# A change to a kernel

A Trainium2 kernel in Tile. Each change is traced through the code before it is run; then its result is given, and at the end why.

## The inputs

From the reference program:

~~~python
D_MODEL = 1024
BATCH = 1
SEQ = 1024
DEPTH = 1
CHUNK = 64
GLA_HEADS = 4
GLA_DK = D_MODEL // 2 // GLA_HEADS
GLA_DV = D_MODEL // GLA_HEADS
GLA_QK = GLA_HEADS * GLA_DK
GLA_V = GLA_HEADS * GLA_DV
GLA_GATE_RANK = 16
GLA_TAU = 16.0
SGU_GROUPS = 4
SGU_BLOCK = 128
SGU_WIDTH = D_MODEL
SGU_DG = SGU_WIDTH // SGU_GROUPS
D_FF = -(-8 * D_MODEL // (3 * 256)) * 256
EPS = 1e-6
IN_SPLITS = (GLA_QK, GLA_QK, GLA_V, GLA_V, GLA_GATE_RANK,
             SGU_WIDTH, SGU_WIDTH, D_MODEL, D_MODEL)
D_IN = int(sum(IN_SPLITS))
IN_OFFSETS = tuple(int(o) for o in np.cumsum(IN_SPLITS)[:-1])
kernel_name = "hybrid_gla_sgu_swiglu_sandwich"
_drawn_inputs = setup_inputs
def setup_inputs(seed: int = 0) -> dict:
    key = jax.random.key(seed)
    ks = jax.random.split(key, 20)
    L = DEPTH
    nrm = jax.random.normal
    def gain(k, shape):
        return 1.0 + 0.05 * nrm(k, shape, jnp.float32)
    return {
        "x": nrm(ks[0], (BATCH, SEQ, D_MODEL), jnp.float32),
        "norm_pre_mix": gain(ks[1], (L, D_MODEL)),
        "w_in": nrm(ks[2], (L, D_MODEL, D_IN), jnp.float32) * D_MODEL ** -0.5,
        "w_gate_up": nrm(ks[3], (L, GLA_GATE_RANK, GLA_QK), jnp.float32) * GLA_GATE_RANK ** -0.5,
        "b_gate": 0.01 * nrm(ks[4], (L, GLA_QK), jnp.float32),
        "gla_norm": gain(ks[5], (L, GLA_HEADS, GLA_DV)),
        "sgu_ln_g": gain(ks[6], (L, SGU_GROUPS, SGU_DG)),
        "sgu_ln_b": 0.02 * nrm(ks[7], (L, SGU_GROUPS, SGU_DG), jnp.float32),
        "w_spatial": nrm(ks[8], (L, SGU_GROUPS, SGU_BLOCK, SGU_BLOCK), jnp.float32) * SGU_BLOCK ** -0.5,
        "b_spatial": 1.0 + 0.02 * nrm(ks[9], (L, SGU_GROUPS, SGU_BLOCK), jnp.float32),
        "w_branch_gla": nrm(ks[10], (L, GLA_V, D_MODEL), jnp.float32) * GLA_V ** -0.5,
        "w_branch_sgu": nrm(ks[11], (L, SGU_WIDTH, D_MODEL), jnp.float32) * SGU_WIDTH ** -0.5,
        "w_out": nrm(ks[12], (L, D_MODEL, D_MODEL), jnp.float32) * D_MODEL ** -0.5,
        "norm_post_mix": gain(ks[13], (L, D_MODEL)),
        "norm_pre_ffn": gain(ks[14], (L, D_MODEL)),
        "w_ffn_in": nrm(ks[15], (L, D_MODEL, 2 * D_FF), jnp.float32) * D_MODEL ** -0.5,
        "w_ffn_out": nrm(ks[16], (L, D_FF, D_MODEL), jnp.float32) * D_FF ** -0.5,
        "norm_post_ffn": gain(ks[17], (L, D_MODEL)),
    }
def setup_inputs(seed=0):
    import zlib
    import numpy as np
    out = dict(_drawn_inputs(seed))
    spreads = {}
    factors = {}
    for name, (base, spread) in spreads.items():
        noise = np.random.default_rng([zlib.crc32(name.encode()), seed]).standard_normal(out[name].shape)
        drawn = base * np.exp(spread * noise) if base else spread * noise
        out[name] = __import__('jax').numpy.asarray(drawn.astype(out[name].dtype))
    for name, factor in factors.items():
        out[name] = (out[name] * factor).astype(out[name].dtype)
    return out
~~~

## The kernel

This version passes the check below. Parts that the changes do not touch are left out, as marked.

~~~python
from contextlib import ExitStack
import concourse.bass as bass
import concourse.tile as tile
from concourse import mybir
from concourse.masks import make_identity
from concourse._compat import with_exitstack
F32 = mybir.dt.float32
F32R = mybir.dt.float32r
AF = mybir.ActivationFunctionType
ALU = mybir.AluOpType
PSUM = bass.MemoryType.PSUM
DRAM = bass.MemoryType.DRAM
P = 128
D = 1024
S = 1024
KT = D // P
NT = S // P
HEADS = 4
DK = 128
DV = 256
DFF = 2816
NF = DFF // P
EPS = 1e-6
OQ, OK, OV, OR, OA, OU, OSV, OG1, OG2 = 0, 512, 1024, 2048, 3072, 3088, 4112, 5136, 6160
@with_exitstack
def hybrid_block(ctx, tc, I, out):
    nc = tc.nc
    x = I["x"][0]
    w_in = I["w_in"][0]
    cst = ctx.enter_context(tc.tile_pool(name="cst", bufs=1))
    pa = ctx.enter_context(tc.tile_pool(name="pa", bufs=14))
    pw = ctx.enter_context(tc.tile_pool(name="pw", bufs=4))
    pr = ctx.enter_context(tc.tile_pool(name="pr", bufs=4))
    pl = ctx.enter_context(tc.tile_pool(name="pl", bufs=2))
    px = ctx.enter_context(tc.tile_pool(name="px", bufs=11))
    py = ctx.enter_context(tc.tile_pool(name="py", bufs=2))
    pst = ctx.enter_context(tc.tile_pool(name="pst", bufs=3))
    pm = ctx.enter_context(tc.tile_pool(name="pm", bufs=8))
    ps = ctx.enter_context(tc.tile_pool(name="ps", bufs=4, space=PSUM))
    pt = ctx.enter_context(tc.tile_pool(name="pt", bufs=4, space=PSUM))
    pd = ctx.enter_context(tc.tile_pool(name="pd", bufs=1, space=DRAM))
    def dram(name, shape):
        return pd.tile(shape, F32, tag=name, name=name)
# ... lines 44 to 47 left out
    g2_d = dram("g2_d", [KT, P, S])
    yg_d = dram("yg_d", [KT, P, S])
    ys_d = dram("ys_d", [KT, P, S])
    m_d = dram("m_d", [KT, P, S])
    x1_d = dram("x1_d", [NT, P, D])
    f_d = dram("f_d", [2, NF, P, 512])
    def big(dt, name):
        return pa.tile([P, 4, 512], dt, tag="A", name=name)
    def slot(name, shape=(P, 1024), dt=F32):
        return px.tile(list(shape), dt, tag="X", name=name)
    def load(name, src, shape=(P, 1024)):
        t = pl.tile(list(shape), F32, tag="L", name=name)
        nc.sync.dma_start(out=t, in_=src)
        return t
    def bank(name):
        return ps.tile([P, 512], F32, tag="mm", name=name)
    def tbank(name):
        return pt.tile([P, 512], F32, tag="tp", name=name)
    def small(name, shape):
        return pm.tile(shape, F32, tag="m", name=name)
    def split(hi, lo, src):
        nc.scalar.activation(hi, src, AF.Copy)
        nc.vector.tensor_tensor(out=lo, in0=src, in1=hi, op=ALU.subtract)
    def by4(t):
        return t.rearrange("p (a b) -> p a b", a=4)
    def gain(name):
        return load(f"gain_{name}", I[name][0][None, :].broadcast_to([P, 1024]))
    mhalf = cst.tile([P, 8], F32, name="mhalf")
    nc.gpsimd.memset(mhalf, -0.5)
    ident = cst.tile([P, P], F32, name="ident")
    make_identity(nc, ident)
    def power(rs):
        nc.gpsimd.tensor_tensor(out=rs, in0=rs, in1=mhalf[:, : rs.shape[-1]], op=ALU.pow)
    def rsqrt_mean(ss, n, name):
        rs = small(f"rs_{name}", [P, ss.shape[-1]])
        nc.vector.tensor_scalar(out=rs, in0=ss, scalar1=1.0 / n, scalar2=EPS, op0=ALU.mult, op1=ALU.add)
        power(rs)
        return rs
    def prod3(acc, lh, ll, rh, rl, first, last, onto=False):
        nc.tensor.matmul(acc, lhsT=lh, rhs=rh, start=first, stop=False, skip_group_check=onto)
        nc.tensor.matmul(acc, lhsT=lh, rhs=rl, start=False, stop=False, skip_group_check=onto)
        nc.tensor.matmul(acc, lhsT=ll, rhs=rh, start=False, stop=last, skip_group_check=onto)
    class Background:
        def __init__(self):
            self.tasks = []
        def add(self, gen):
            self.tasks.append(gen)
            return gen
        def step(self, n):
            while n > 0 and self.tasks:
                try:
                    next(self.tasks[0])
                    n -= 1
                except StopIteration:
                    self.tasks.pop(0)
        def need(self, gen):
            while any(t is gen for t in self.tasks):
                self.step(1)
        def drain(self):
            while self.tasks:
                self.step(1)
    bg = Background()
    class Operands:
        def __init__(self, name):
            self.name = name
            self.raw = {}
            self.hl = {}
        def quad(self, r, c):
            if (r, c) not in self.raw:
                self.raw[r, c] = big(F32, f"{self.name}raw{r}{c}")
            return self.raw[r, c]
        def put(self, m, src, cols):
            if m not in self.hl:
                self.hl[m] = (big(F32R, f"{self.name}h{m}"), big(F32R, f"{self.name}l{m}"))
            hi, lo = self.hl[m]
            split(hi[:, :, cols], lo[:, :, cols], src)
        def tile(self, row, tt):
            r = tt // 4
            cols = slice((tt % 4) * P, (tt % 4) * P + P)
            for c in range(2):
                b = tbank(f"tp_{self.name}{tt}{c}")
                for j in range(4):
                    nc.tensor.transpose(b[:, j * P : (j + 1) * P], row[:, (c * 4 + j) * P : (c * 4 + j + 1) * P], ident)
                nc.scalar.activation(self.quad(r, c)[:, :, cols], by4(b), AF.Copy)
        def sum(self, m, x, y, op, cols, eng):
            t = py.tile([P, 4, P], F32, tag="Y", name=f"{self.name}s{m}")
            eng.tensor_tensor(out=t, in0=x[:, :, cols], in1=y[:, :, cols], op=op)
            self.put(m, t, cols)
        def second(self, tt):
            cols = slice((tt % 4) * P, (tt % 4) * P + P)
            self.put(4, self.raw[1, 1][:, :, cols], cols)
            self.sum(2, self.raw[1, 0], self.raw[1, 1], ALU.add, cols, nc.vector)
        def first(self, tt):
            cols = slice((tt % 4) * P, (tt % 4) * P + P)
            a11, a12, a22 = self.raw[0, 0], self.raw[0, 1], self.raw[1, 1]
            self.put(3, a11[:, :, cols], cols)
            self.sum(5, a11, a12, ALU.add, cols, nc.vector)
            self.sum(1, a11, a22, ALU.add, cols, nc.gpsimd)
        def rest(self):
            a11, a12, a21, a22 = self.raw[0, 0], self.raw[0, 1], self.raw[1, 0], self.raw[1, 1]
            s7 = [slot(f"{self.name}s7{i}", (P, 2, 512)) for i in range(2)]
            nc.gpsimd.tensor_tensor(out=a21, in0=a21, in1=a11, op=ALU.subtract)
            for i in range(2):
                two = slice(2 * i, 2 * i + 2)
                nc.vector.tensor_tensor(out=s7[i], in0=a12[:, two], in1=a22[:, two], op=ALU.subtract)
            hi, lo = big(F32R, f"{self.name}h6"), big(F32R, f"{self.name}l6")
            self.hl[6] = (hi, lo)
            for i in range(2):
                two = slice(2 * i, 2 * i + 2)
                split(hi[:, two], lo[:, two], a21[:, two])
            hi, lo = big(F32R, f"{self.name}h7"), big(F32R, f"{self.name}l7")
            self.hl[7] = (hi, lo)
            for i in range(2):
                two = slice(2 * i, 2 * i + 2)
                split(hi[:, two], lo[:, two], s7[i])
            self.raw = {}
    ORDER = (4, 2, 3, 5, 1, 6, 7)
    class Pair:
        def __init__(self, name, W, c0, c1, done):
            self.name, self.W, self.c0, self.c1, self.done = name, W, c0, c1, done
            self.w = {}
            self.raw = None
            self.park = {}
            self.out = [None, None]
        def fetch(self):
            self.raw = []
            for k in range(2):
                t = pr.tile([P, 4, 256], F32, tag="raw", name=f"raw_{self.name}{k}")
                rows = self.W[k * 512 : (k + 1) * 512, :].rearrange("(k p) c -> p k c", p=P)
                if self.c1 == self.c0 + P:
                    nc.sync.dma_start(out=t, in_=rows[:, :, self.c0 : self.c0 + 256])
                else:
                    nc.sync.dma_start(out=t[:, :, 0:P], in_=rows[:, :, self.c0 : self.c0 + P])
                    nc.sync.dma_start(out=t[:, :, P:256], in_=rows[:, :, self.c1 : self.c1 + P])
                self.raw.append(t)
        def prepare(self, m):
            a, b = self.raw
            w11, w12, w21, w22 = a[:, :, 0:P], a[:, :, P:256], b[:, :, 0:P], b[:, :, P:256]
            ops = {2: (w11,), 5: (w22,), 4: (w21, w11, ALU.subtract), 3: (w12, w22, ALU.subtract),
                   1: (w11, w22, ALU.add), 6: (w11, w12, ALU.add), 7: (w21, w22, ALU.add)}[m]
            src = ops[0]
            if len(ops) == 3:
                src = py.tile([P, 4, P], F32, tag="Y", name=f"wsum_{self.name}{m}")
                nc.vector.tensor_tensor(out=src, in0=ops[0], in1=ops[1], op=ops[2])
            w = pw.tile([P, 2, 4, P], F32R, tag="w", name=f"w_{self.name}{m}")
            split(w[:, 0], w[:, 1], src)
            self.w[m] = w
        def product(self, m, A):
            hi, lo = A.hl[m]
            w = self.w.pop(m)
            base = {6: 3, 7: 1}.get(m)
            acc = self.park[base, "bank"] if base else bank(f"{self.name}_m{m}")
            for k in range(4):
                prod3(acc, w[:, 0, k], w[:, 1, k], hi[:, k], lo[:, k], base is None and k == 0, k == 3, base is not None)
            self.collect(m, acc)
        def collect(self, m, acc):
            pk = self.park
            T1, T2 = slice(0, 512), slice(512, 1024)
            def emit(col, half, in0, in1):
                if self.out[col] is None:
                    self.out[col] = slot(f"{self.name}_o{col}")
                o = self.out[col][:, T2 if half else T1]
                nc.vector.tensor_tensor(out=o, in0=in0, in1=in1, op=ALU.add)
                self.done(self, col, half, o)
# ... lines 212 to 219 left out
            elif m == 5:
                pk["b"] = slot(f"{self.name}_pb", (P, 2, 512))
                nc.scalar.activation(pk["b"][:, 0], acc, AF.Copy)
                emit(1, 0, pk[3, "bank"], pk["b"][:, 0])
                nc.vector.tensor_tensor(out=pk["a"][:, 0], in0=pk["a"][:, 0], in1=pk["b"][:, 0], op=ALU.subtract)
            elif m == 1:
                pk[1, "bank"] = acc
                nc.scalar.activation(pk["b"][:, 1], acc, AF.Copy)
                nc.vector.tensor_tensor(out=pk["b"][:, 1], in0=pk["b"][:, 1], in1=pk["a"][:, 1], op=ALU.subtract)
            elif m == 6:
                emit(1, 1, acc, pk["b"][:, 1])
            elif m == 7:
                emit(0, 0, acc, pk["a"][:, 0])
                self.park = None
    LEAD = 2
    class Stream:
        def __init__(self, pairs, A, twin):
            self.A = A
            self.todo = []
            if twin:
                a, b = pairs[:2]
                for g in ((4, 2), (3, 5)):
                    self.todo += [(p, m) for p in (a, b) for m in g]
                self.todo += [(p, m) for m in (1, 6, 7) for p in (a, b)]
                pairs = pairs[2:]
            for p in pairs:
                self.todo += [(p, m) for m in ORDER]
            self.order = []
            for p, _ in self.todo:
                if p not in self.order:
                    self.order.append(p)
            self.at = 0
            self.ready = 0
            self.fetched = 0
        def fetch(self, n):
            while self.fetched < min(n, len(self.order)):
                self.order[self.fetched].fetch()
                self.fetched += 1
        def prepare(self, n):
            while self.ready < min(n, len(self.todo)):
                p, m = self.todo[self.ready]
                self.fetch(self.order.index(p) + 1)
                p.prepare(m)
                self.ready += 1
        def run(self, n=None, fill=0):
            end = len(self.todo) if n is None else min(len(self.todo), self.at + n)
            while self.at < end:
                p, m = self.todo[self.at]
                self.prepare(self.at + 1 + LEAD)
                self.fetch(self.order.index(p) + 2)
                p.product(m, self.A)
                self.at += 1
                bg.step(fill)
    ones = cst.tile([P, 1], F32, name="ones")
    nc.vector.memset(ones, 1.0)
    zero = cst.tile([P, 1], F32, name="zero")
    nc.vector.memset(zero, 0.0)
    later = cst.tile([P, P], F32, name="later")
# ... lines 278 to 282 left out
    laterr = cst.tile([P, P], F32R, name="laterr")
    nc.vector.tensor_copy(laterr, later)
    chunks = cst.tile([P, 2], F32, name="chunks")
    nc.vector.memset(chunks, 0.0)
    nc.vector.memset(chunks[0:64, 0:1], 1.0 / 16)
    nc.vector.memset(chunks[64:128, 1:2], 1.0 / 16)
    decay = cst.tile([P, HEADS, NT * 2], F32, name="decay")
    vecs = cst.tile([P, 24], F32, name="vecs")
    ln_g, ln_b, gn = vecs[:, 0:8], vecs[:, 8:16], vecs[:, 16:24]
    A = Operands("a")
    g_pre = slot("g_pre")
    nc.sync.dma_start(out=g_pre, in_=I["norm_pre_mix"][0:1, :].broadcast_to([P, D]))
    def norm_tile(tt):
        xt = load(f"x_{tt}", x[tt * P : (tt + 1) * P, :])
        a = slot(f"a_{tt}")
        ss = small(f"ss_{tt}", [P, 1])
        nc.scalar.activation(a, xt, AF.Square, accum_out=ss)
        rs = rsqrt_mean(ss, D, f"a{tt}")
        nc.vector.scalar_tensor_tensor(out=a, in0=xt, scalar=rs, in1=g_pre, op0=ALU.mult, op1=ALU.mult)
        A.tile(a, tt)
    def store(dst, t):
        nc.gpsimd.dma_start(out=dst, in_=t)
    def to_dram(func, dst, base):
        def done(p, col, half, o):
            nc.scalar.activation(o, o, func)
            if (col, half) in ((0, 0), (1, 1)):
                store(dst[base + col], p.out[col])
        return done
    heads = [dict() for _ in range(HEADS)]
    groups = [dict() for _ in range(4)]
    def kq_done(h):
        def done(p, col, half, o):
            if col == 1:
                nc.scalar.activation(o, o, AF.Copy, scale=DK ** -0.5)
            if (col, half) == (0, 0):
                heads[h]["k"], heads[h]["q"] = p.out
                heads[h]["kt"] = bg.add(k_rows(h))
        return done
    def v_done(h):
        def done(p, col, half, o):
            if (col, half) == (0, 0):
                heads[h]["vT"] = p.out
                heads[h]["scan"] = bg.add(scan(h))
        return done
    def r_done(h):
        def done(p, col, half, o):
            nc.scalar.activation(o, o, AF.Silu)
            if (col, half) in ((0, 0), (1, 1)):
                bg.need(heads[h]["scan"])
                t = load(f"ot_{h}{col}", o_d[h * 2 + col])
                nc.vector.tensor_tensor(out=t, in0=t, in1=p.out[col], op=ALU.mult)
                store(yg_d[h * 2 + col], t)
        return done
    def sv_done(g):
        def done(p, col, half, o):
            nc.scalar.activation(o, o, AF.Gelu_apprx_tanh)
            if (col, half) == (0, 0):
                groups[g]["vT"] = p.out
                bg.add(spatial(g))
        return done
    def low_rank():
        wa = slot("wa", (P, KT, 16))
        nc.sync.dma_start(out=wa, in_=w_in[:, OA : OA + 16].rearrange("(k p) c -> p k c", p=P))
        wah = slot("wah", (P, KT, 64), F32R)
        nc.vector.tensor_copy(wah, zero.broadcast_to([P, KT * 64]).rearrange("p (k c) -> p k c", k=KT))
        split(wah[:, :, 0:16], wah[:, :, 32:48], wa)
        al = slot("al", (96, S))
        nc.gpsimd.memset(al[64:96, :], 1.0)
        for half in range(2):
            acc = bank(f"al_{half}")
            terms = ((3, 0), (7, 1), (4, 1)) if half == 0 else ((6, 0), (3, 0), (4, 1))
            n = 0
            for m, c in terms:
                hi, lo = A.hl[m]
                for k in range(4):
                    for part in (hi, lo):
                        nc.tensor.matmul(acc[0:64], lhsT=wah[:, c * 4 + k, :], rhs=part[:, k], start=n == 0,
                                         stop=n == 23)
                        n += 1
            nc.scalar.activation(al[0:64, half * 512 : half * 512 + 512], acc[0:64], AF.Copy)
        return al
    def decays(al):
        wg = slot("wg", (96, 512))
        nc.gpsimd.memset(wg, 0.0)
        nc.sync.dma_start(out=wg[0:16, :], in_=I["w_gate_up"][0])
        nc.sync.dma_start(out=wg[32:48, :], in_=I["w_gate_up"][0])
        nc.sync.dma_start(out=wg[64:65, :], in_=I["b_gate"][0:1, :])
        lh = slot("lh", (P, 1024), F32R)
        ll = slot("ll", (P, 1024), F32R)
        e = slot("e")
        for h in range(HEADS):
            lgs = []
            for q in range(2):
                lg = tbank(f"lg_{h}{q}")
                lgs.append(lg)
                for j in range(4):
                    tt = q * 4 + j
                    nc.tensor.matmul(lg[:, j * P : (j + 1) * P], lhsT=al[:, tt * P : (tt + 1) * P],
                                     rhs=wg[:, h * P : (h + 1) * P], start=True, stop=True)
                nc.scalar.activation(e[:, q * 512 : q * 512 + 512], lg, AF.Abs)
            yield
            nc.scalar.activation(e, e, AF.Exp, scale=-1.0)
            nc.scalar.activation(e, e, AF.Ln, bias=ones)
            for q in range(2):
                cols = slice(q * 512, q * 512 + 512)
                nc.vector.scalar_tensor_tensor(out=e[:, cols], in0=lgs[q], scalar=0.0, in1=e[:, cols], op0=ALU.min,
                                               op1=ALU.subtract)
            split(lh, ll, e)
            yield
            tot = tbank(f"tot_{h}")
            for tt in range(NT):
                nc.tensor.matmul(tot[:, 2 * tt : 2 * tt + 2], lhsT=e[:, tt * P : (tt + 1) * P], rhs=chunks, start=True,
                                 stop=True)
            nc.scalar.activation(decay[:, h], tot[:, 0 : NT * 2], AF.Exp)
            yield
            kd = slot(f"kd_{h}")
            for q in range(2):
                cols = slice(q * 512, q * 512 + 512)
                gg = tbank(f"gg_{h}{q}")
                nc.tensor.matmul(gg, lhsT=laterr, rhs=lh[:, cols], start=True, stop=False)
                nc.tensor.matmul(gg, lhsT=laterr, rhs=ll[:, cols], start=False, stop=True)
                nc.scalar.activation(kd[:, cols], gg, AF.Exp)
            store(kd_d[h], kd)
            yield
    def k_rows(h):
        bg.need(heads[0]["decays"])
        kd = load(f"kdl_{h}", kd_d[h])
        kk = slot(f"kk_{h}")
        for q in range(2):
            b = tbank(f"kt_{h}{q}")
# ... lines 413 to 419 left out
    def scan(h):
# ... lines 421 to 424 left out
        def rows(half):
            v[half] = slot(f"v_{h}{half}", (P, 4, DV))
            for q in range(2):
                b = tbank(f"vt_{h}{half}{q}")
                for j in range(2):
                    tt = half * 4 + q * 2 + j
                    for c in range(2):
                        nc.tensor.transpose(b[:, (j * 2 + c) * P : (j * 2 + c + 1) * P],
                                            hd["vT"][c][:, tt * P : (tt + 1) * P], ident)
                nc.scalar.activation(v[half][:, q * 2 : q * 2 + 2, :], b.rearrange("p (a b) -> p a b", a=2), AF.Copy)
                yield
        def update(tt):
            ubs = [tbank(f"u_{h}{tt}{c}") for c in range(2)]
            for j in range(2):
                for c in range(2):
                    part = slice(c * 64, c * 64 + 64)
                    nc.tensor.matmul(ubs[c][:, j * DV : (j + 1) * DV],
                                     lhsT=hd["kk"][part, (tt + j) * P : (tt + j + 1) * P],
                                     rhs=v[(tt + j) // 4][part, (tt + j) % 4, :], start=True, stop=True)
            return ubs
        for half in range(2):
            yield from rows(half)
        on = None
        for tt in range(NT):
# ... lines 449 to 452 left out
            for c in range(2):
                st = pst.tile([P, DV], F32, tag="st", name=f"st_{h}{tt}{c}")
# ... lines 455 to 494 left out
    def mixer_constants():
        wsp = slot("wsp", (P, 4, P))
        nc.sync.dma_start(out=wsp, in_=I["w_spatial"][0].rearrange("g i j -> i g j"))
        wT = cst.tile([P, 4, P], F32, name="wT")
# ... lines 499 to 518 left out
    def spatial(g):
        vT = groups[g]["vT"]
        wT, bias = groups[0]["wT"], groups[0]["bias"]
        for half in range(2):
            vn = slot(f"vn_{g}{half}", (P, 4, DV))
            for q in range(2):
                b = tbank(f"st_{g}{half}{q}")
# ... lines 526 to 532 left out
                for j in range(2):
                    nc.vector.bn_stats(out=bs[:, j], in_=b[:, j * DV : (j + 1) * DV])
                    nc.vector.bn_aggr(out=mv[:, j], in_=bs[:, j])
                rs = small(f"rsv_{g}{half}{q}", [P, 2])
                nc.vector.tensor_scalar(out=rs, in0=mv[:, :, 1], scalar1=EPS, scalar2=None, op0=ALU.add)
                power(rs)
                for j in range(2):
                    nc.vector.tensor_scalar(out=vn[:, q * 2 + j], in0=b[:, j * DV : (j + 1) * DV],
                                            scalar1=mv[:, j, 0:1], scalar2=rs[:, j : j + 1], op0=ALU.subtract,
                                            op1=ALU.mult)
                yield
            ut = load(f"ut_{g}{half}", u_d[g * 2 : g * 2 + 2, :, half * 512 : half * 512 + 512].rearrange("k p t -> p k t"),
                      (P, 2, 512))
            y = slot(f"ys_{g}{half}", (P, 2, 512))
            for c in range(2):
                ct = g * 2 + c
                mb = tbank(f"mx_{g}{half}{c}")
                for j in range(4):
                    nc.tensor.matmul(mb[:, j * P : (j + 1) * P], lhsT=vn[:, j, c * P : (c + 1) * P], rhs=wT[:, g],
                                     start=True, stop=True)
                nc.vector.scalar_tensor_tensor(out=by4(y[:, c]), in0=by4(mb), scalar=ln_g[:, ct : ct + 1],
                                               in1=bias[:, ct : ct + 1, :].broadcast_to([P, 4, P]), op0=ALU.mult,
                                               op1=ALU.add)
                yield
            nc.vector.tensor_tensor(out=y, in0=y, in1=ut, op=ALU.mult)
            store(ys_d[g * 2 : g * 2 + 2, :, half * 512 : half * 512 + 512].rearrange("k p t -> p k t"), y)
    def pair(kind, i):
        off, dst, func = {"su": (OU, u_d, AF.Gelu_apprx_tanh), "g1": (OG1, g1_d, AF.Sigmoid),
                          "g2": (OG2, g2_d, AF.Sigmoid), "v": (OV, None, None), "r": (OR, None, None),
                          "sv": (OSV, None, None), "kq": (OK, None, None)}[kind]
        done = {"kq": kq_done, "v": v_done, "r": r_done, "sv": sv_done}
        d = done[kind](i) if kind in done else to_dram(func, dst, i * 2)
        if kind == "kq":
            return Pair(f"kq{i}", w_in, OK + i * P, OQ + i * P, d)
        return Pair(f"{kind}{i}", w_in, off + i * 256, off + i * 256 + P, d)
    plan = [("su", 0), ("su", 1), ("kq", 0), ("v", 0), ("kq", 1), ("v", 1), ("su", 2), ("kq", 2), ("v", 2), ("su", 3),
            ("kq", 3), ("v", 3), ("g1", 0), ("r", 0), ("sv", 0), ("g1", 1), ("r", 1), ("sv", 1), ("g1", 2), ("r", 2),
            ("sv", 2), ("g1", 3), ("r", 3), ("sv", 3), ("g2", 0), ("g2", 1), ("g2", 2), ("g2", 3)]
    stream = Stream([pair(k, i) for k, i in plan], A, True)
    for tt in (4, 5, 6, 7):
        norm_tile(tt)
        if tt == 4:
            stream.fetch(1)
        A.second(tt)
    vr = slot("vr", (24, P))
    nc.sync.dma_start(out=vr[0:8], in_=I["sgu_ln_g"][0].rearrange("g (c p) -> (g c) p", p=P))
    nc.sync.dma_start(out=vr[8:16], in_=I["sgu_ln_b"][0].rearrange("g (c p) -> (g c) p", p=P))
    nc.sync.dma_start(out=vr[16:24], in_=I["gla_norm"][0].rearrange("g (c p) -> (g c) p", p=P))
    stream.run(2)
    for tt in (0, 1, 2, 3):
        norm_tile(tt)
        A.first(tt)
    stream.run(2)
    A.rest()
    stream.run(10)
    al = low_rank()
    b = tbank("vecT")
    nc.tensor.transpose(b[:, 0:24], vr, ident[0:24, 0:24])
    nc.vector.tensor_copy(vecs, b[:, 0:24])
    heads[0]["decays"] = bg.add(decays(al))
    stream.run(70, 2)
    bg.add(mixer_constants())
    stream.run(None, 2)
    bg.drain()
    def weights(W, c0, tag):
        ws = []
        for i in range(2):
            raw = pr.tile([P, 4, 256], F32, tag="raw", name=f"raw_{tag}{i}")
            nc.sync.dma_start(out=raw, in_=W[i * 512 : (i + 1) * 512, c0 : c0 + 256].rearrange("(k p) c -> p k c", p=P))
            for j in range(2):
                w = pw.tile([P, 2, 2, 256], F32R, tag="w", name=f"w_{tag}{i}{j}")
                split(w[:, 0], w[:, 1], raw[:, 2 * j : 2 * j + 2])
                ws.append(w)
        return ws
    def col_tile(A, ws, c, half, name):
        acc = bank(name)
        cols = slice(c * P, c * P + P)
        for kt in range(KT):
            hi, lo = A[kt // 4][half]
            w = ws[kt // 2]
            prod3(acc, w[:, 0, kt % 2, cols], w[:, 1, kt % 2, cols], hi[:, kt % 4, :], lo[:, kt % 4, :],
                  kt == 0, kt == KT - 1)
        return acc
    def load_quads(src, name):
        A = [[None, None], [None, None]]
        for half in range(2):
            for q in range(2):
                hi, lo = big(F32R, f"{name}h{q}{half}"), big(F32R, f"{name}l{q}{half}")
                A[q][half] = (hi, lo)
                for i in range(2):
                    k0 = q * 4 + i * 2
                    t = load(f"{name}r{q}{half}{i}",
                             src[k0 : k0 + 2, :, half * 512 : half * 512 + 512].rearrange("k p t -> p k t"), (P, 2, 512))
                    split(hi[:, i * 2 : i * 2 + 2], lo[:, i * 2 : i * 2 + 2], t)
        return A
    ysT = load_quads(ys_d, "ys")
    wb = I["w_branch_sgu"][0]
    for j in range(4):
        w = weights(wb, j * 256, f"bs{j}")
        for c in range(2):
            ct = j * 2 + c
            gt = load(f"g2t_{ct}", g2_d[ct])
            for half in range(2):
                acc = col_tile(ysT, w, c, half, f"bs_{ct}{half}")
                cols = slice(half * 512, half * 512 + 512)
                nc.vector.tensor_tensor(out=gt[:, cols], in0=acc, in1=gt[:, cols], op=ALU.mult)
            store(m_d[ct], gt)
    ygT = load_quads(yg_d, "yg")
    wb = I["w_branch_gla"][0]
    mT = [[None, None], [None, None]]
    for j in range(4):
        w = weights(wb, j * 256, f"bg{j}")
        for half in (1, 0):
            if j % 2 == 0:
                mT[j // 2][half] = (big(F32R, f"mh{j}{half}"), big(F32R, f"ml{j}{half}"))
            hi, lo = mT[j // 2][half]
            for c in range(2):
                ct = j * 2 + c
                acc = col_tile(ygT, w, c, half, f"bg_{ct}{half}")
                gt = pl.tile([P, 2, 512], F32, tag="L", name=f"g1t_{ct}{half}")
                cols = slice(half * 512, half * 512 + 512)
                nc.sync.dma_start(out=gt[:, 0], in_=g1_d[ct, :, cols])
                nc.sync.dma_start(out=gt[:, 1], in_=m_d[ct, :, cols])
                m = slot(f"m_{ct}{half}", (P, 512))
                nc.vector.tensor_tensor(out=m, in0=acc, in1=gt[:, 0], op=ALU.mult)
                nc.vector.tensor_tensor(out=m, in0=m, in1=gt[:, 1], op=ALU.add)
                split(hi[:, ct % 4], lo[:, ct % 4], m)
    def wide_weights(W, rows, j, tag, pools):
        ws = []
        for i in range(0, len(rows), 2):
            raw = pr.tile([P, 2, 512], F32, tag="raw", name=f"raw_{tag}{i}")
            r0 = rows[i] * P
            nc.sync.dma_start(out=raw, in_=W[r0 : r0 + 2 * P, j * 512 : (j + 1) * 512].rearrange("(k p) c -> p k c", p=P))
            for k in range(2):
                pool, tg = pools(rows[i + k])
                w = pool.tile([P, 2, 512], F32R, tag=tg, name=f"w_{tag}{i + k}")
                split(w[:, 0], w[:, 1], raw[:, k])
                ws.append(w)
        return ws
    def residual(mix, ss, xt, g, name):
        rs = rsqrt_mean(ss, D, name)
        nc.vector.scalar_tensor_tensor(out=mix, in0=mix, scalar=rs, in1=g, op0=ALU.mult, op1=ALU.mult)
        nc.vector.tensor_tensor(out=xt, in0=xt, in1=mix, op=ALU.add)
    def gain_slot(name):
        t = slot(f"gain_{name}")
        nc.sync.dma_start(out=t, in_=I[name][0:1, :].broadcast_to([P, D]))
        return t
    g_pm = gain_slot("norm_post_mix")
    g_pf = gain_slot("norm_pre_ffn")
    Hs = Operands("h")
    wf = I["w_ffn_in"][0]
    fpend = {}
    def f_done(i):
        def done(p, col, half, o):
            if col == 0:
                nc.scalar.activation(o, o, AF.Silu)
            if half in fpend.setdefault(i, {}):
                a, b = p.out[0], p.out[1]
                cols = slice(half * 512, half * 512 + 512)
                nc.vector.tensor_tensor(out=a[:, cols], in0=a[:, cols], in1=b[:, cols], op=ALU.mult)
                store(f_d[half, i], a[:, cols])
            fpend[i][half] = True
        return done
    fstream = Stream([Pair(f"f{i}", wf, i * P, DFF + i * P, f_done(i)) for i in range(NF)], Hs, True)
    mixes = {}
    wo = I["w_out"][0]
    for half, j, fin in ((1, 0, False), (1, 1, True), (0, 1, False), (0, 0, True)):
        w = wide_weights(wo, list(range(KT)), j, f"wo{half}{j}", lambda k: (pw, "w") if k < 4 else (px, "X"))
        for tt in range(half * 4, half * 4 + 4):
            acc = bank(f"wo_{tt}{j}")
            c = slice((tt % 4) * P, (tt % 4) * P + P)
            for kt in range(KT):
                hi, lo = mT[kt // 4][half]
                prod3(acc, hi[:, kt % 4, c], lo[:, kt % 4, c], w[kt][:, 0], w[kt][:, 1], kt == 0, kt == KT - 1)
            if not fin:
                mixes[tt] = (slot(f"mix_{tt}"), small(f"ssm_{tt}", [P, 4]))
            mix, ss = mixes[tt]
            cols = slice(j * 512, j * 512 + 512)
            nc.scalar.activation(mix[:, cols], acc, AF.Square, accum_out=ss[:, j : j + 1])
            nc.scalar.activation(mix[:, cols], acc, AF.Copy)
            if fin:
                xt = load(f"xr_{tt}", x[tt * P : (tt + 1) * P, :])
                nc.vector.tensor_tensor(out=ss[:, 2:3], in0=ss[:, 0:1], in1=ss[:, 1:2], op=ALU.add)
                residual(mix, ss[:, 2:3], xt, g_pm, f"pm{tt}")
                store(x1_d[tt], xt)
                nc.scalar.activation(mix, xt, AF.Square, accum_out=ss[:, 3:4])
                rs = rsqrt_mean(ss[:, 3:4], D, f"pf{tt}")
                nc.vector.scalar_tensor_tensor(out=mix, in0=xt, scalar=rs, in1=g_pf, op0=ALU.mult, op1=ALU.mult)
                Hs.tile(mix, tt)
                if half == 1:
                    Hs.second(tt)
                else:
                    Hs.first(tt)
    fstream.run(4)
    Hs.rest()
    fstream.run()
    g_po = gain_slot("norm_post_ffn")
    w2 = I["w_ffn_out"][0]
    HOLD = 6
    fT = None
    mixes = {}
    for half, j, fin in ((1, 0, False), (1, 1, True), (0, 1, False), (0, 0, True)):
        if not fin:
            fT = []
            for f0 in range(0, NF, 4):
                n = min(4, NF - f0)
                hi, lo = big(F32R, f"fh{half}{f0}"), big(F32R, f"fl{half}{f0}")
                for i in range(0, n, 2):
                    t = load(f"fr{half}{f0}{i}", f_d[half, f0 + i : f0 + i + 2].rearrange("k p t -> p k t"), (P, 2, 512))
                    split(hi[:, i : i + 2], lo[:, i : i + 2], t)
                fT.append((hi, lo))
        w = []
        accs = [bank(f"fo_{half}{j}{t}") for t in range(4)]
        def fmul(f, t):
            hi, lo = fT[f // 4]
            prod3(accs[t], hi[:, f % 4, t * P : (t + 1) * P], lo[:, f % 4, t * P : (t + 1) * P], w[f][:, 0],
                  w[f][:, 1], f == 0, f == NF - 1)
        last = half == 0 and fin
        cut = NF - HOLD if last else NF - 2
        for f in range(0, NF, 2):
            w += wide_weights(w2, [f, f + 1], j, f"w2{half}{j}{f}", lambda k: (px, "X") if last and k >= cut else (pw, "w"))
            if f < cut:
                for ff in (f, f + 1):
                    for t in range(4):
                        fmul(ff, t)
        for t in range(4):
            tt = half * 4 + t
            for f in range(cut, NF):
                fmul(f, t)
            if not fin:
                mixes[tt] = (slot(f"y_{tt}"), small(f"ssy_{tt}", [P, 3]))
            mix, ss = mixes[tt]
            cols = slice(j * 512, j * 512 + 512)
            nc.scalar.activation(mix[:, cols], accs[t], AF.Square, accum_out=ss[:, j : j + 1])
            nc.scalar.activation(mix[:, cols], accs[t], AF.Copy)
            if fin:
                xt = load(f"x1_{tt}", x1_d[tt])
                nc.vector.tensor_tensor(out=ss[:, 2:3], in0=ss[:, 0:1], in1=ss[:, 1:2], op=ALU.add)
                residual(mix, ss[:, 2:3], xt, g_po, f"po{tt}")
                nc.sync.dma_start(out=out[0, tt * P : (tt + 1) * P, :], in_=xt)
_INS = ["x", "norm_pre_mix", "w_in", "w_gate_up", "b_gate", "gla_norm", "sgu_ln_g", "sgu_ln_b", "w_spatial",
        "b_spatial", "w_branch_gla", "w_branch_sgu", "w_out", "norm_post_mix", "norm_pre_ffn", "w_ffn_in",
        "w_ffn_out", "norm_post_ffn"]
def kernel(**inputs):
    import numpy as np
    import concourse.bacc as bacc
    from concourse.bass_utils import run_bass_kernel_spmd as run
    nc = bacc.Bacc("TRN2", target_bir_lowering=False, num_devices=1)
    arrays, I = {}, {}
    for n in _INS:
        a = np.ascontiguousarray(inputs[n])
        arrays[f"in_{n}"] = a
        I[n] = nc.dram_tensor(f"in_{n}", a.shape, mybir.dt.from_np(a.dtype), kind="ExternalInput").ap()
    out = nc.dram_tensor("out_0", (1, S, D), F32, kind="ExternalOutput").ap()
    with tile.TileContext(nc) as tc:
        hybrid_block(tc, I, out)
    r = run(nc, [arrays], core_ids=[0])
    return r.results[0]["out_0"]
~~~

## The check

Each version is built for the chip and then run in the instruction-level simulator with its race detector on. The run must end, and the outputs must be finite and agree with the reference within bounds. A version can fail by a data race, a semaphore race, a deadlock, NaN or inf, wrong values, a read of memory that it has not written, or a refusal by the build. The simulator fills memory that was never written with NaN and refuses most reads of bytes that still belong to an earlier tile. Tile gives a tile its slot at its first write; tiles of one tag take their slots in the order in which the code first writes them, while other ready work may be reordered; a deadlock over slots is found when the kernel is built.

## Change 1, to the kernel above

~~~diff
--- before.py
+++ after.py
@@ -27,6 +27,7 @@
     nc = tc.nc
     x = I["x"][0]
     w_in = I["w_in"][0]
+    ctx.enter_context(tc.manual_schedule(engines={mybir.EngineType.SP}))
     cst = ctx.enter_context(tc.tile_pool(name="cst", bufs=1))
     pa = ctx.enter_context(tc.tile_pool(name="pa", bufs=14))
     pw = ctx.enter_context(tc.tile_pool(name="pw", bufs=4))
@@ -139,8 +140,10 @@
             self.sum(2, self.raw[1, 0], self.raw[1, 1], ALU.add, cols, nc.vector)
         def first(self, tt):
             cols = slice((tt % 4) * P, (tt % 4) * P + P)
+            self.put(3, self.raw[0, 0][:, :, cols], cols)
+        def sums(self, tt):
+            cols = slice((tt % 4) * P, (tt % 4) * P + P)
             a11, a12, a22 = self.raw[0, 0], self.raw[0, 1], self.raw[1, 1]
-            self.put(3, a11[:, :, cols], cols)
             self.sum(5, a11, a12, ALU.add, cols, nc.vector)
             self.sum(1, a11, a22, ALU.add, cols, nc.gpsimd)
         def rest(self):
@@ -236,9 +239,10 @@
         def __init__(self, pairs, A, twin):
             self.A = A
             self.todo = []
+            self.hold = 11 if twin else 0
             if twin:
                 a, b = pairs[:2]
-                for g in ((4, 2), (3, 5)):
+                for g in ((4, 2), (3,), (5,)):
                     self.todo += [(p, m) for p in (a, b) for m in g]
                 self.todo += [(p, m) for m in (1, 6, 7) for p in (a, b)]
                 pairs = pairs[2:]
@@ -266,7 +270,8 @@
             while self.at < end:
                 p, m = self.todo[self.at]
                 self.prepare(self.at + 1 + LEAD)
-                self.fetch(self.order.index(p) + 2)
+                if self.at >= self.hold:
+                    self.fetch(self.order.index(p) + 2)
                 p.product(m, self.A)
                 self.at += 1
                 bg.step(fill)
@@ -290,10 +295,8 @@
     vecs = cst.tile([P, 24], F32, name="vecs")
     ln_g, ln_b, gn = vecs[:, 0:8], vecs[:, 8:16], vecs[:, 16:24]
     A = Operands("a")
-    g_pre = slot("g_pre")
-    nc.sync.dma_start(out=g_pre, in_=I["norm_pre_mix"][0:1, :].broadcast_to([P, D]))
     def norm_tile(tt):
-        xt = load(f"x_{tt}", x[tt * P : (tt + 1) * P, :])
+        xt = xts[tt]
         a = slot(f"a_{tt}")
         ss = small(f"ss_{tt}", [P, 1])
         nc.scalar.activation(a, xt, AF.Square, accum_out=ss)
@@ -381,6 +384,7 @@
                                      rhs=wg[:, h * P : (h + 1) * P], start=True, stop=True)
                 nc.scalar.activation(e[:, q * 512 : q * 512 + 512], lg, AF.Abs)
             yield
+            yield
             nc.scalar.activation(e, e, AF.Exp, scale=-1.0)
             nc.scalar.activation(e, e, AF.Ln, bias=ones)
             for q in range(2):
@@ -388,7 +392,8 @@
                 nc.vector.scalar_tensor_tensor(out=e[:, cols], in0=lgs[q], scalar=0.0, in1=e[:, cols], op0=ALU.min,
                                                op1=ALU.subtract)
             split(lh, ll, e)
-            yield
+            for _ in range(4):
+                yield
             tot = tbank(f"tot_{h}")
             for tt in range(NT):
                 nc.tensor.matmul(tot[:, 2 * tt : 2 * tt + 2], lhsT=e[:, tt * P : (tt + 1) * P], rhs=chunks, start=True,
@@ -541,6 +546,7 @@
                                             scalar1=mv[:, j, 0:1], scalar2=rs[:, j : j + 1], op0=ALU.subtract,
                                             op1=ALU.mult)
                 yield
+            yield
             ut = load(f"ut_{g}{half}", u_d[g * 2 : g * 2 + 2, :, half * 512 : half * 512 + 512].rearrange("k p t -> p k t"),
                       (P, 2, 512))
             y = slot(f"ys_{g}{half}", (P, 2, 512))
@@ -569,22 +575,32 @@
             ("kq", 3), ("v", 3), ("g1", 0), ("r", 0), ("sv", 0), ("g1", 1), ("r", 1), ("sv", 1), ("g1", 2), ("r", 2),
             ("sv", 2), ("g1", 3), ("r", 3), ("sv", 3), ("g2", 0), ("g2", 1), ("g2", 2), ("g2", 3)]
     stream = Stream([pair(k, i) for k, i in plan], A, True)
-    for tt in (4, 5, 6, 7):
+    xts = {}
+    for tt in (4, 5, 6, 7, 0, 1, 2, 3):
+        xts[tt] = slot(f"x_{tt}")
+        nc.sync.dma_start(out=xts[tt], in_=x[tt * P : (tt + 1) * P, :])
+        if tt == 4:
+            g_pre = slot("g_pre")
+            nc.sync.dma_start(out=g_pre, in_=I["norm_pre_mix"][0:1, :].broadcast_to([P, D]))
+        if tt in (6, 7):
+            stream.fetch(tt - 5)
         norm_tile(tt)
-        if tt == 4:
-            stream.fetch(1)
-        A.second(tt)
+        if tt > 3:
+            A.second(tt)
+        else:
+            A.first(tt)
+            if tt < 2:
+                stream.run(2)
+    stream.run(2)
     vr = slot("vr", (24, P))
     nc.sync.dma_start(out=vr[0:8], in_=I["sgu_ln_g"][0].rearrange("g (c p) -> (g c) p", p=P))
     nc.sync.dma_start(out=vr[8:16], in_=I["sgu_ln_b"][0].rearrange("g (c p) -> (g c) p", p=P))
     nc.sync.dma_start(out=vr[16:24], in_=I["gla_norm"][0].rearrange("g (c p) -> (g c) p", p=P))
-    stream.run(2)
     for tt in (0, 1, 2, 3):
-        norm_tile(tt)
-        A.first(tt)
+        A.sums(tt)
     stream.run(2)
     A.rest()
-    stream.run(10)
+    stream.run(6)
     al = low_rank()
     b = tbank("vecT")
     nc.tensor.transpose(b[:, 0:24], vr, ident[0:24, 0:24])
@@ -613,9 +629,9 @@
             prod3(acc, w[:, 0, kt % 2, cols], w[:, 1, kt % 2, cols], hi[:, kt % 4, :], lo[:, kt % 4, :],
                   kt == 0, kt == KT - 1)
         return acc
-    def load_quads(src, name):
+    def load_quads(src, name, halves):
         A = [[None, None], [None, None]]
-        for half in range(2):
+        for half in halves:
             for q in range(2):
                 hi, lo = big(F32R, f"{name}h{q}{half}"), big(F32R, f"{name}l{q}{half}")
                 A[q][half] = (hi, lo)
@@ -625,7 +641,7 @@
                              src[k0 : k0 + 2, :, half * 512 : half * 512 + 512].rearrange("k p t -> p k t"), (P, 2, 512))
                     split(hi[:, i * 2 : i * 2 + 2], lo[:, i * 2 : i * 2 + 2], t)
         return A
-    ysT = load_quads(ys_d, "ys")
+    ysT = load_quads(ys_d, "ys", (0, 1))
     wb = I["w_branch_sgu"][0]
     for j in range(4):
         w = weights(wb, j * 256, f"bs{j}")
@@ -637,7 +653,7 @@
                 cols = slice(half * 512, half * 512 + 512)
                 nc.vector.tensor_tensor(out=gt[:, cols], in0=acc, in1=gt[:, cols], op=ALU.mult)
             store(m_d[ct], gt)
-    ygT = load_quads(yg_d, "yg")
+    ygT = load_quads(yg_d, "yg", (1, 0))
     wb = I["w_branch_gla"][0]
     mT = [[None, None], [None, None]]
     for j in range(4):
@@ -669,10 +685,14 @@
                 split(w[:, 0], w[:, 1], raw[:, k])
                 ws.append(w)
         return ws
-    def residual(mix, ss, xt, g, name):
-        rs = rsqrt_mean(ss, D, name)
-        nc.vector.scalar_tensor_tensor(out=mix, in0=mix, scalar=rs, in1=g, op0=ALU.mult, op1=ALU.mult)
-        nc.vector.tensor_tensor(out=xt, in0=xt, in1=mix, op=ALU.add)
+    def scaled_half(mix, ss, acc, j, g):
+        cols = slice(j * 512, j * 512 + 512)
+        nc.vector.tensor_tensor(out=mix[:, cols], in0=acc, in1=g[:, cols], op=ALU.mult)
+        junk = py.tile([P, 512], F32, tag="Y", name="junk")
+        nc.scalar.activation(junk, acc, AF.Square, accum_out=ss[:, j : j + 1])
+    def both(ss, name):
+        nc.vector.tensor_tensor(out=ss[:, 2:3], in0=ss[:, 0:1], in1=ss[:, 1:2], op=ALU.add)
+        return rsqrt_mean(ss[:, 2:3], D, name)
     def gain_slot(name):
         t = slot(f"gain_{name}")
         nc.sync.dma_start(out=t, in_=I[name][0:1, :].broadcast_to([P, D]))
@@ -696,6 +716,7 @@
     fstream = Stream([Pair(f"f{i}", wf, i * P, DFF + i * P, f_done(i)) for i in range(NF)], Hs, True)
     mixes = {}
     wo = I["w_out"][0]
+    late = None
     for half, j, fin in ((1, 0, False), (1, 1, True), (0, 1, False), (0, 0, True)):
         w = wide_weights(wo, list(range(KT)), j, f"wo{half}{j}", lambda k: (pw, "w") if k < 4 else (px, "X"))
         for tt in range(half * 4, half * 4 + 4):
@@ -704,43 +725,52 @@
             for kt in range(KT):
                 hi, lo = mT[kt // 4][half]
                 prod3(acc, hi[:, kt % 4, c], lo[:, kt % 4, c], w[kt][:, 0], w[kt][:, 1], kt == 0, kt == KT - 1)
+            if late:
+                late()
+                late = None
             if not fin:
                 mixes[tt] = (slot(f"mix_{tt}"), small(f"ssm_{tt}", [P, 4]))
+            if tt == 3 and fin:
+                fstream.prepare(2)
             mix, ss = mixes[tt]
-            cols = slice(j * 512, j * 512 + 512)
-            nc.scalar.activation(mix[:, cols], acc, AF.Square, accum_out=ss[:, j : j + 1])
-            nc.scalar.activation(mix[:, cols], acc, AF.Copy)
+            scaled_half(mix, ss, acc, j, g_pm)
             if fin:
                 xt = load(f"xr_{tt}", x[tt * P : (tt + 1) * P, :])
-                nc.vector.tensor_tensor(out=ss[:, 2:3], in0=ss[:, 0:1], in1=ss[:, 1:2], op=ALU.add)
-                residual(mix, ss[:, 2:3], xt, g_pm, f"pm{tt}")
+                rs = both(ss, f"pm{tt}")
+                nc.vector.scalar_tensor_tensor(out=xt, in0=mix, scalar=rs, in1=xt, op0=ALU.mult, op1=ALU.add)
                 store(x1_d[tt], xt)
                 nc.scalar.activation(mix, xt, AF.Square, accum_out=ss[:, 3:4])
                 rs = rsqrt_mean(ss[:, 3:4], D, f"pf{tt}")
                 nc.vector.scalar_tensor_tensor(out=mix, in0=xt, scalar=rs, in1=g_pf, op0=ALU.mult, op1=ALU.mult)
-                Hs.tile(mix, tt)
-                if half == 1:
-                    Hs.second(tt)
-                else:
-                    Hs.first(tt)
-    fstream.run(4)
+                def late(mix=mix, tt=tt):
+                    Hs.tile(mix, tt)
+                    if tt > 3:
+                        Hs.second(tt)
+                    else:
+                        Hs.first(tt)
+    fstream.run(3)
+    late()
+    for tt in range(4):
+        Hs.sums(tt)
+    fstream.run(3)
     Hs.rest()
     fstream.run()
     g_po = gain_slot("norm_post_ffn")
     w2 = I["w_ffn_out"][0]
     HOLD = 6
-    fT = None
     mixes = {}
+    def load_f(half):
+        fT = []
+        for f0 in range(0, NF, 4):
+            n = min(4, NF - f0)
+            hi, lo = big(F32R, f"fh{half}{f0}"), big(F32R, f"fl{half}{f0}")
+            for i in range(0, n, 2):
+                t = load(f"fr{half}{f0}{i}", f_d[half, f0 + i : f0 + i + 2].rearrange("k p t -> p k t"), (P, 2, 512))
+                split(hi[:, i : i + 2], lo[:, i : i + 2], t)
+            fT.append((hi, lo))
+        return fT
+    fT = load_f(1)
     for half, j, fin in ((1, 0, False), (1, 1, True), (0, 1, False), (0, 0, True)):
-        if not fin:
-            fT = []
-            for f0 in range(0, NF, 4):
-                n = min(4, NF - f0)
-                hi, lo = big(F32R, f"fh{half}{f0}"), big(F32R, f"fl{half}{f0}")
-                for i in range(0, n, 2):
-                    t = load(f"fr{half}{f0}{i}", f_d[half, f0 + i : f0 + i + 2].rearrange("k p t -> p k t"), (P, 2, 512))
-                    split(hi[:, i : i + 2], lo[:, i : i + 2], t)
-                fT.append((hi, lo))
         w = []
         accs = [bank(f"fo_{half}{j}{t}") for t in range(4)]
         def fmul(f, t):
@@ -755,21 +785,35 @@
                 for ff in (f, f + 1):
                     for t in range(4):
                         fmul(ff, t)
+        now = fT
+        if fin and half == 1:
+            nxt = load_f(0)
         for t in range(4):
             tt = half * 4 + t
+            fT = now
             for f in range(cut, NF):
                 fmul(f, t)
             if not fin:
                 mixes[tt] = (slot(f"y_{tt}"), small(f"ssy_{tt}", [P, 3]))
             mix, ss = mixes[tt]
-            cols = slice(j * 512, j * 512 + 512)
-            nc.scalar.activation(mix[:, cols], accs[t], AF.Square, accum_out=ss[:, j : j + 1])
-            nc.scalar.activation(mix[:, cols], accs[t], AF.Copy)
+            scaled_half(mix, ss, accs[t], j, g_po)
             if fin:
-                xt = load(f"x1_{tt}", x1_d[tt])
-                nc.vector.tensor_tensor(out=ss[:, 2:3], in0=ss[:, 0:1], in1=ss[:, 1:2], op=ALU.add)
-                residual(mix, ss[:, 2:3], xt, g_po, f"po{tt}")
-                nc.sync.dma_start(out=out[0, tt * P : (tt + 1) * P, :], in_=xt)
+                if half == 1:
+                    xt = slot(f"x1_{tt}")
+                    nc.sync.dma_start(out=xt, in_=x1_d[tt])
+                else:
+                    xt = load(f"x1_{tt}", x1_d[tt])
+                rs = both(ss, f"po{tt}")
+                for q in (1, 0):
+                    cols = slice(q * 512, q * 512 + 512)
+                    nc.vector.scalar_tensor_tensor(out=xt[:, cols], in0=mix[:, cols], scalar=rs, in1=xt[:, cols],
+                                                   op0=ALU.mult, op1=ALU.add)
+                    if last:
+                        nc.sync.dma_start(out=out[0, tt * P : (tt + 1) * P, cols], in_=xt[:, cols])
+                if not last:
+                    store(out[0, tt * P : (tt + 1) * P, :], xt)
+        if fin and half == 1:
+            fT = nxt
 _INS = ["x", "norm_pre_mix", "w_in", "w_gate_up", "b_gate", "gla_norm", "sgu_ln_g", "sgu_ln_b", "w_spatial",
         "b_spatial", "w_branch_gla", "w_branch_sgu", "w_out", "norm_post_mix", "norm_pre_ffn", "w_ffn_in",
         "w_ffn_out", "norm_post_ffn"]
~~~

### Trace

1. Hunks in order.
- `tc.manual_schedule(engines={SP})`: SP DMAs keep code order.
- `first` loses sums 5 and 1 to the new `sums`; tag "A".
- `Stream`: twin order becomes 4,2 / 3 / 5 and `hold = 11` gates early fetches; tags "raw", "w", PSUM "mm".
- `x_{tt}` moves from "L" to "X"; `g_pre` follows x_4.
- `decays` gains five yields per head, `spatial` one per half.
- The prologue is reordered; `run(10)` becomes `run(6)`.
- `load_quads` takes `halves`.
- `residual` becomes `scaled_half`/`both`, with `junk` in "Y".
- `late` defers `Hs.tile`; `fstream` runs 3, 3, rest.
- `load_f(0)` is hoisted; the final add and stores change.

2. Twin order. The todo list is a4 a2 b4 b2 a3 b3 a5 b5 a1 b1 a6 b6 a7 b7. Counts: `run(2)` at tt=0, at tt=1, after the loop, after `sums`, then 6, making 14. The old 2+2+10 was also 14, so `low_rank` still follows all twins. a4/a2/b4/b2 need hl[4] and hl[2], filled by `second(4..7)`. a3/b3 run after `first(0..3)`, a5/b5 after the four `sums`, 6 and 7 after `rest`. Every operand is written first.

3. Do four "mm" banks suffice? At a5 the banks held are a3 and b3, with a5 and b5 temporary, each released by its Copy to `pk["b"]`. At b1 the held ones are a3, b3, a1, b1: four. 6 and 7 accumulate on `pk[base,"bank"]` and take none. It fits.

4. Raw fetches under in-order SP. "raw" has 4 slots, two per pair. Pair 3 would reuse slots of the twins; pair a's are last read by `prepare(7)` of a (index 12), emitted at at=10 through `prepare(13)`. The gate opens at at=11 after `prepare(14)`, which emits b7 too. So the fetch waits only on earlier readers. Mid-stream, at a pair's first product the previous pair is fully prepared, and the next fetch takes its slots. `fstream` behaves the same.

5. "A" in the prologue: raw 2, h/l of 4 and 2 make 6; raw00, raw01 8; h3/l3 10; sums 5 and 1 give 14. `rest` reuses a11, a12, a22, a21 as they die. The total is 14 of 14.

6. "X" in the prologue, 11 slots. In the tt loop: g_pre, x, a, plus pa and out0 of both pairs, 7. At `rest`, now after a5/b5: pa, pb, out0, out1 for two pairs are 8, `vr` 9, two `s7` 11. This is exactly full, provided unseen branches 4, 2 and 3 of `collect` allocate only pa and out0 (`pk["a"]` is used with two halves, and the visible emits leave (0,1) to them). Products 1, 6 and 7 allocate nothing more, and `s7` dies at its split.

7. Do the added yields overfill "X"? Each head now takes 8 calls; at fill 2, kd is written in products 4, 8, 12, 16. Products 1-7 are kq0, 8-14 v0. At product 12: al, wg, lh, ll, e, k, q, plus v0's pa, pb, out0, out1 make 11, and kd_2 is a twelfth. Is that a cycle? kd_2's Exp waits for a slot. v0's m6 and m7 need no new X tile, only weights whose raw data is already fetched and banks already held. They finish independently and release pa and pb; head 3's first segment also lets al and wg go, using the two remaining "tp" banks. ACT and DVE are not in the manual set, so this work can go ahead. kd_2 then gets its slot: a delay, not a deadlock.

8. `decays` ends at product 16, rather than 8, so k_rows(0) and scan(0) start about four products later than v0's completion. Their X allocations in left-out lines cannot be totalled. scan(1)'s inputs are complete only at product 28, and su2 and su3 give slack. Two `lg` banks stay held across the extra yield, but only the head task of `bg` steps. This stays an open residue.

9. SP order with DRAM round trips: `kdl`, `ot`, `ut`, `g2t` loads each wait on a gpsimd store emitted earlier, whose producers need no later SP load in the printed lines.

10. Gla branch "A": ygT 8 plus mT 8 is 16 against 14. mT[1][0]'s splits at j=2 half 0 wait until j=3 half 1 has read ygT half 1. Does in-order SP break that? j=3's weights use "raw", freed by the weight splits, and "w", freed by matmuls of j=2; gt loads use "L", freed by DVE multiplies and adds into X tiles `m`. None waits for the blocked split, so j=3 half 1 runs and frees four. With `halves=(1, 0)` the loading of the last ygT tiles waits only on the ys phase, earlier in code.

11. Output projection. "A": mT 8 plus Hs raw 2, h/l 4 and 2 is 14; mT half 1 dies before raw00, raw01, h3, l3; `sums` comes after mT half 0 is dead. "X": g_pm, g_pf, 4 weights, 4 mixes is 10; at (0,1) the late mix_7 plus 4 weights plus 2 is 7. `late` binds mix and tt as defaults; tt=7 runs at tt=0 of the next half, tt=3 by the explicit `late()`. `fstream.run(3)` is a4 a2 b4, needing only 4 and 2; the next three are b2 a3 b3, after `first(3)`. Sum 5 is ready before `run()`. `fstream.prepare(2)` takes two "w" slots after tt=3's matmuls.

12. Algebra: old was xt + mix·rs·g; new is (acc·g)·rs + xt, with the squares taken from unscaled acc. Same value. DVE reads one PSUM input and one SBUF input; the Trainium skill's PSUM page allows at most one from PSUM. `junk` [P,512] F32 equals the 2 KiB "Y" tile. `ss` columns 0, 1 are both written before `both`.

13. Final phase. load_f makes 6 groups, 12 tiles. At (1,1), groups 0-4 are read only for f<20, already emitted; group 5 keeps 2. 2+12 is 14. `load_f` has its own local fT, `now` keeps the old list for `fmul`, and `fT = nxt` comes after the loop. In SP order the fr loads precede x1 loads, waiting only on earlier fmuls. Last pass "X": 6 weights, 4 mixes, g_po is 11; xt uses "L" there. Half 1's x1 slots are freed by their stores. Both output halves of each row tile are written.

14. Weighing: no printed line yields a fault. The riskiest access is kd_2 as twelfth X tile, closed by `product` for 6 and 7 using `self.park[base, "bank"]` and releasing pb at m6 and pa at m7. The exact fits at `rest` and `load_f(0)` also hold. The remaining risk is a slot cycle in the unseen `scan` under in-order SP. The forecast is a pass, with deadlock as the alternative.

Verdict before the run: it passes the check (chance of passing: 77 in 100).

### Result

The version passed the check.

## Why change 1 passed

A near version deadlocked:

~~~text
DeadlockException: Deadlock detected!
Tile raw_kq00_353 (needed by I-354, InstDMACopy from kernel.py::183) is waiting for a slot of tag 'raw' of pool 'pr' (bufs=4); all of that tag's slots are held by raw_su00_190, raw_su01_192, raw_su10_221, raw_su11_223.
If the tiles on a line above must be live at the same time, raise bufs= for their tag or give some of them another tag.
  line 829, in kernel: with tile.TileContext(nc) as tc:
~~~

From that version to this one:

~~~diff
--- before.py
+++ after.py
@@ -240,4 +240,5 @@
             self.A = A
             self.todo = []
+            self.hold = 11 if twin else 0
             if twin:
                 a, b = pairs[:2]
@@ -270,5 +271,6 @@
                 p, m = self.todo[self.at]
                 self.prepare(self.at + 1 + LEAD)
-                self.fetch(self.order.index(p) + 2)
+                if self.at >= self.hold:
+                    self.fetch(self.order.index(p) + 2)
                 p.product(m, self.A)
                 self.at += 1
~~~

The easiest place to break is the fetch of pair three, `kq0`, now that `tc.manual_schedule` keeps SP DMAs in code order. "raw" has four slots, and `su0` and `su1` fill them until their m=6 weights (the first tile of a pair) and m=7 weights (the second) are built.

The new prologue runs products between x loads. Without the gate, the product at `self.at` = 2 (su1, m=4, in the tt=1 trip) calls `self.fetch(self.order.index(p) + 2)`, which is `fetch(3)`. The `kq0` load then precedes the x_2 and x_3 loads on SP. The near version's message names this load: `raw_kq00_353` waiting, all four slots held by su0 and su1.

The rest of the cycle is likely, since the message lists only the slots. The m=6 weights, whose building would free the first slot, need "w" slots freed by products. Those reach m=3, whose operand needs all of x_0 to x_3, and x_2 and x_3 sit behind the blocked load.

`if self.at >= self.hold` with hold 11 delays the fetch until all x loads are queued and `self.prepare(self.at + 1 + LEAD)` has prepared all 14 twin entries. In the earlier kernel the product at index 2 ran after every `norm_tile`, and SP was not in manual order.

The rule comes from the code and the message: an in-order DMA must not wait for a slot whose release needs a later DMA on that queue.

On a chip. No chip run of this version is shown, and a pass in the simulator leaves that open.

The trace in hindsight. Step 4 decided it: "The gate opens at at=11 after `prepare(14)`". It closed the slot reuse but never placed the early `kq0` load ahead of x_2 and x_3, and step 14 ranked "kd_2 as twelfth X tile" as riskiest instead.

False steps:
- Step 1, "`decays` gains five yields per head": one plus three is four (4 before, 8 now).
- Step 8, "about four products later than v0's completion": v0 ends at product 14, and the 32 calls of `decays` end in 16, so `k_rows(0)` first steps in 17, three later.

Steps 6 and 8 rested on left-out lines of `collect`, `k_rows` and `scan`. The pass settles for this build that no slot cycle arises there, including step 7's kd_2.

To carry over. When a change puts a DMA queue in code order and interleaves compute with its loads, check for each prefetch that the slots it needs can be freed without any load queued behind it.
